# A change to a kernel

A Trainium2 kernel in raw Bass. Each change is traced through the code before it is run; then its result is given, and at the end why.

## The inputs

From the reference program:

~~~python
D_MODEL = 1024
BATCH = 1
SEQ = 1024
DEPTH = 1
MIX_WIDTH = D_MODEL
PLE_DIM = 256
DA_WIDTH = MIX_WIDTH // 2
DA_HEADS = 4
DA_V_DIM = DA_WIDTH // DA_HEADS
DA_HEAD_DIM = DA_V_DIM // 2
ROT_DIM = DA_HEAD_DIM // 4
ROPE_THETA = 500000.0
Q_BLOCK = 128
HG_WIDTH = MIX_WIDTH - DA_WIDTH
HG_HEADS = 4
HG_KEY_DIM = HG_WIDTH // HG_HEADS
HG_VAL_DIM = HG_WIDTH // HG_HEADS
CHUNK = 64
D_FF = 2816
CONV_WIDTH = 3
EPS = 1e-6
IN_SPLIT_SIZES = (
    DA_HEADS * 2 * DA_HEAD_DIM,
    DA_HEADS * 2 * DA_HEAD_DIM,
    DA_HEADS * DA_V_DIM,
    HG_HEADS * HG_KEY_DIM,
    HG_HEADS * HG_KEY_DIM,
    HG_HEADS * HG_KEY_DIM,
    HG_HEADS * HG_VAL_DIM,
    HG_HEADS * HG_VAL_DIM,
)
IN_COLS = sum(IN_SPLIT_SIZES)
IN_SPLIT_POINTS = tuple(int(c) for c in np.cumsum(IN_SPLIT_SIZES)[:-1])
HEAD_DIM = 64
CONV_HEADS = 4
ATTN_HEADS = 8
SGU_HEADS = 4
CONV_W = CONV_HEADS * HEAD_DIM
ATTN_W = ATTN_HEADS * HEAD_DIM
SGU_W = SGU_HEADS * HEAD_DIM
D_MIX = CONV_W + ATTN_W + SGU_W
def setup_inputs(seed=0):
    out = dict(first_inputs(seed))
    for name, value in second_inputs(seed + 1).items():
        if name != "x":
            out[name + "_2"] = value
    return out
def setup_inputs(seed=0):
    import zlib
    import numpy as np
    out = dict(_drawn_inputs(seed))
    spreads = {}
    factors = {'lam_q1': 64.0,
     'hg_lb_gamma': 3.104,
     'ffn_conv_b': 5.149,
     'norm_ple_g': 6.537,
     'q_norm_g_2': 5.144,
     'k_norm_g_2': 7.132,
     'sgu_norm_g_2': 6.376,
     'sgu_b_2': 4.696,
     'norm3_g_2': 36.358}
    for name, (base, spread) in spreads.items():
        noise = np.random.default_rng([zlib.crc32(name.encode()), seed]).standard_normal(out[name].shape)
        drawn = base * np.exp(spread * noise) if base else spread * noise
        out[name] = jnp.asarray(drawn.astype(out[name].dtype))
    for name, factor in factors.items():
        out[name] = (out[name] * factor).astype(out[name].dtype)
    return out
~~~

## The kernel

This version passes the check below. Parts that the changes do not touch are left out, as marked.

~~~python
import itertools
from contextlib import ExitStack
import numpy as np
import concourse.bass as bass
from concourse import mybir
F32 = mybir.dt.float32
F32R = mybir.dt.float32r
I32 = mybir.dt.int32
ALU = mybir.AluOpType
ACT = mybir.ActivationFunctionType
AX_X = mybir.AxisListType.X
P = 128
T = 1024
HALF = 512
KT = 8
# ... lines 16 to 75 left out
B_OF = ("T4", "T1", "T3", "B11", "T2", "B21", "B22")
# ... lines 77 to 91 left out
class Plan:
    def __init__(self, turn, n_pairs, depths, prior, orders):
        self.turn, self.n_pairs = turn, n_pairs
        m0 = [sum(depths[:g]) for g in range(len(depths))]
        self.groups = [list(range(m, m + d)) for m, d in zip(m0, depths)]
# ... lines 97 to 108 left out
        self.index = {kind: n for n, kind in enumerate(self.kinds)}
        self.depth_of = {m: jj for ms in self.groups for jj, m in enumerate(ms)}
        self.group_of = {m: g for g, ms in enumerate(self.groups) for m in ms}
        self.slot = [[o for first, o in orders if n >= first][-1][n % 4] for n in range(self.entries)]
        self.before = [max([m for m in range(n) if self.slot[m] == self.slot[n]], default=None)
                       for n in range(self.entries)]
# ... lines 115 to 120 left out
        for g, ms in enumerate(self.groups):
# ... lines 122 to 152 left out
        for ms in self.groups:
            for jj, m in enumerate(ms):
# ... lines 155 to 190 left out
SEGS = [seg for j in range(KT) for seg in
# ... lines 192 to 200 left out
def da_slots(h):
# ... lines 202 to 204 left out
    return [[steps.pop(0) for _ in range(n)] for n in (1, 1, 0) + (1, 2, 1) * (KT - 1) + (1, 1, 0)]
# ... lines 206 to 212 left out
def hg_slots(h):
    steps = filling(*hg_fill(h), 1)[0]
    counts = (5, 6, 3, 3, 2, 3, 2, 4, 2, 1, 2, 1, 2, 3, 2, 2, 2, 3)
    slots = [[steps.pop(0) for _ in range(n)] for n in counts]
    return slots
def out_fill():
    steps = filling(U_OUT, KT, 1, HEADS, 0, 51)[0]
    counts = (2, 5, 4, 3, 3, 3, 3, 3, 3, 3, 3, 3, 2, 3, 2, 2, 2, 2)
    return [[steps.pop(0) for _ in range(n)] for n in counts]
# ... lines 222 to 227 left out
def sb_slots(p):
# ... lines 229 to 233 left out
    return [[steps.pop(0) for _ in range(m)] for m in counts]
S_SUM = 13
def bass_two_blocks(nc, io):
    ctx = ExitStack()
    with ctx:
        def at(name, cols, off, dt=F32, parts=P):
            shape = [parts, *cols] if isinstance(cols, tuple) else [parts, cols]
            return nc.alloc_sbuf_tensor_at(name, shape, dt, offset=SBUF_BASE + off)
        def sem(name):
            return ctx.enter_context(nc.semaphore(name))
        KB = 1024
# ... lines 245 to 263 left out
        VEC_END = CST + 928 + (4 * NVEC + 31) // 32 * 32
        der = at("der", NDER, VEC_END)
        SM_END = VEC_END + (4 * NDER + 31) // 32 * 32
        rows = at("rows", (2, 16), SM_END)
        dsum = at("dsum", (2, 2, KT), SM_END + 128)
        rsm = at("rsm", P, SM_END + 256)
        guard = at("guard", P, SM_END + 256 + 512)
        one = cst[:, 0:1]
        invf = cst[:, 4:5]
        lower_rows, upper_rows = cst[:, 72:104], cst[:, 56:88]
        heads = (cst[:, 24:56], cst[:, 8:40])
        S0 = 64 * KB
        spread = at("spread", T, -15 * KB)
        spread_g = at("spread_g", T, (64 + 48) * KB)
        xpart = [at(f"part{k}", T, (16 + 4 * k if k < 4 else 32 + 4 * k) * KB) for k in range(KT)]
        ma_hi = [at(f"ma_hi{k}", T, o * KB, F32R) for k, o in enumerate((-15, -11, -7, 64))]
        ma_lo = [at(f"ma_lo{k}", T, (128 + 4 * k) * KB, F32R) for k in range(HEADS)]
        mg_hi = [at(f"mg_hi{k}", T, S0 + o * KB, F32R) for k, o in enumerate((8, 12, 36, 52))]
        mg_lo = [at(f"mg_lo{k}", T, S0 + o * KB, F32R) for k, o in enumerate((4, 32, 48, 24))]
        dq = [at("dq_even", (2, T), S0), at("dq_odd", (2, T), 144 * KB)]
        dqs = [[at(f"dqs{m}_even", T, (152 + 4 * m) * KB, F32R) for m in range(2)],
# ... lines 285 to 292 stand in the diff
        de1 = at("de1", T, S0 + 24 * KB)
        dwt = at("dwt", (2, HALF), S0 + 32 * KB)
        cosm = at("cosm", T, S0 + 40 * KB)
        sinm = at("sinm", T, S0 + 44 * KB)
        ang = at("ang", T, S0 + 49 * KB)
        ang2 = at("ang2", 64, S0 + 53 * KB)
        ang0 = at("ang0", 64, S0 + 53 * KB + 256)
        angt = at("angt", 64, S0 + 53 * KB + 512)
        third_hi = at("third_hi", T, S0 + 24 * KB, F32R)
        third_lo = at("third_lo", T, S0 + 32 * KB, F32R)
        other_q = dvt[:, :, :].rearrange("p c e -> p (c e)")
        posi = at("posi", 64, S0 + 57 * KB, mybir.dt.int32)
        turn_ = [at("turn_sin", 64, S0 + 58 * KB), at("turn_cos", 64, S0 + 58 * KB + 256),
                 at("turn_neg", 64, S0 + 58 * KB + 512)]
        hq = [at("hq_even", T, S0), at("hq_odd", T, TMP)]
        hz = [[at("hzf_even", T, S0 + 4 * KB), at("hzb_even", T, S0 + 8 * KB)],
              [at("hzf_odd", T, TMP + 4 * KB), at("hzb_odd", T, TMP + 8256 + 4096)]]
        hv = at("hv", T, S0 + 12 * KB)
        hg = at("hg", T, S0 + 16 * KB)
        hvt = at("hvt", (KT, P), S0 + 20 * KB)
        hk = at("hk", (2, T), S0 + 24 * KB)
# ... lines 314 to 350 left out
        p_raw = [at(f"p_raw{k}", T, S0 + o * KB) for k, o in enumerate((32, 56))]
        e_hi = at("e_hi", (PT, T), S0 + 40 * KB, F32R)
        e_lo_ = [at(f"e_lo_{k}", T, S0 + o * KB, F32R) for k, o in enumerate((32, 56))]
# ... lines 354 to 358 left out
        class Operands:
            def __init__(self, name, places, squares, ring_at, stage_at, raw_at, sum_at):
                self.comb = [[at(f"{name}_comb{n}{j}", (4, HALF), pl[n] * KB, F32R) for n in range(2)]
                             for j, pl in enumerate(places)]
                self.stage = [at(f"{name}_stage{j}", (4, HALF), pl[1] * KB) for j, pl in enumerate(places)]
                self.lower = [[at(f"{name}_lower{n}{j}", T, pl[2 + n] * KB, F32R) for n in range(2)]
                              for j, pl in enumerate(places)]
                self.first = [[at(f"{name}_first{n}{j}", HALF, pl[4 + n] * KB, F32R) for n in range(2)]
                              for j, pl in enumerate(places)]
                self.square = [at(f"{name}_square{t}", T, squares[t] * KB) for t in range(2)]
                self.ring = [[at(f"{name}_ring{n}{r}", (3, HALF), o[n] * KB, F32R) for n in range(2)]
                             for r, o in enumerate(ring_at)]
                self.wait_ = [at(f"{name}_wait{r}", (3, HALF), o * KB) for r, o in enumerate(stage_at)]
                self.raw = [quarter] + [[at(f"{name}_raw{jj}{i}", HALF, o * KB)[:, :] for i, o in enumerate(os)]
                                        for jj, os in enumerate(raw_at)]
                self.sums = [asum, chunk] + [at(f"{name}_sum{jj}", HALF, o * KB) for jj, o in enumerate(sum_at)]
# ... lines 375 to 410 left out
        pieces = (slice(0, HALF), slice(HALF, HALF + HALF // 2), slice(HALF + HALF // 2, T))
        def ring(tile, r):
            return tile[:, r // 2, r % 2 * HALF:(r % 2 + 1) * HALF]
        ps = ctx.enter_context(nc.psum_tensor("ps", [P, 8, HALF], F32))
# ... lines 415 to 436 left out
        ss_ready = sem("ss_ready")
        ss_zero = sem("ss_zero")
        st_sum = sem("st_sum")
        st_var = sem("st_var")
        st_root = sem("st_root")
        st_inv = sem("st_inv")
        st_bc = sem("st_bc")
        fac_out = sem("fac_out")
        fac_in = sem("fac_in")
        qk_fac_out = sem("qk_fac_out")
        qk_fac_in = sem("qk_fac_in")
        guarded = sem("guarded")
        rstd_ready = sem("rstd_ready")
        dve_step = sem("dve_step")
        act_step = sem("act_step")
        x_done = sem("x_done")
        xf_ready = sem("xf_ready")
        pos_in = sem("pos_in")
        pool_step = sem("pool_step")
        ang_ready = sem("ang_ready")
        cs_ready = sem("cs_ready")
# ... lines 458 to 465 stand in the diff
        lam_exp = sem("lam_exp")
        swapped = sem("swapped")
        qk_ready = sem("qk_ready")
        v_tr = sem("v_tr")
        v_ready = sem("v_ready")
        scored = sem("scored")
        max_ready = sem("max_ready")
        exp_done = sem("exp_done")
        w_ready = sem("w_ready")
        w_tr = sem("w_tr")
        wt_ready = sem("wt_ready")
        o_mm = sem("o_mm")
        o_half = sem("o_half")
        o_out = sem("o_out")
        o_sq = sem("o_sq")
        mix_ready = sem("mix_ready")
        hmask_in = sem("hmask_in")
        sig_done = sem("sig_done")
        ksum_ready = sem("ksum_ready")
        q_first = sem("q_first")
        k_decayed = sem("k_decayed")
# ... lines 487 to 554 left out
        qk_high = sem("qk_high")
# ... lines 556 to 561 left out
        def _(sp_):
# ... lines 563 to 575 left out
            for n, order in enumerate((2, 0, 1)):
                sp_.wait_ge(cs_ready, n + 1)
                sp_.dma_start(rope[order].rearrange("f (b t) -> (f b) t", t=64), turn_[order][:, :]
                              ).then_inc(cs_out, 16)
            sp_.wait_ge(cs_clear, 3)
            sp_.wait_ge(cs_out, 48)
            for n, m, r in ((2, sinm, 0), (0, sinm, 8), (2, sinm, 64), (0, sinm, 72), (1, cosm, 0),
                            (1, cosm, 8), (1, cosm, 64), (1, cosm, 72)):
                sp_.dma_start(m[r:r + 8, :], rope[n]).then_inc(cs_in, 16)
            sp_.wait_ge(acc_free, half_no(U_DA, 1))
            for r in (0, 64):
                sp_.dma_start(ang[r:r + 8, :], dq[0][r + 8:r + 16, 1, :]).then_inc(swapped, 16)
                sp_.dma_start(ang[r + 8:r + 16, :], dq[0][r:r + 8, 1, :]).then_inc(swapped, 16)
            def swap_rows(h, i):
                t = 1 - i
                sp_.wait_ge(acc_free, half_no(U_DA + 3 * h + i, 1))
                if i:
                    sp_.wait_ge(qk_ready, 2 * h + 1)
                elif h > 1:
                    sp_.wait_ge(st_sum, N_DA + h - 1)
                else:
                    sp_.wait_ge(qk_ready, 2)
                for r in (0, 64):
                    sp_.dma_start(ang[r:r + 8, :], dq[h % 2][r + 8:r + 16, t, :]).then_inc(swap_dma, 16)
# ... lines 600 to 609 stand in the diff
                sp_.dma_start(factors[i], rsm[0:P:16, :]).then_inc(fac_out, 16)
                sp_.wait_ge(fac_out, 16 * (i + 1))
                sp_.wait_ge(mix_ready, i)
                if i >= HEADS:
                    sp_.wait_ge(decayed, 14 * (i - HEADS + 1))
                sp_.dma_start((spread_g if i >= HEADS else spread)[:, :], factors[i].rearrange("(o c) t -> o (c t)", o=1).to_broadcast([P, T])
                              ).then_inc(fac_in, 16)
            for u in range(5, 7):
                load_mix(u)
            for h in range(1, HEADS):
                swap_rows(h, 0)
                load_mix(U_DA + 3 * h + 4)
                if h > 1:
                    spread_factors(N_DA + h - 2)
                swap_rows(h, 1)
                load_mix(U_DA + 3 * h + 5)
                pad_queries(h)
                load_mix(U_DA + 3 * h + 6)
            spread_factors(N_DA + HEADS - 2)
            def weights(name, u0, n, cols=(T, T), first=0, skip=0):
                src = io[name]
# ... lines 631 to 736 left out
            def feed_forward_weights(ff, of, first, second, p_name, emb_name, u0):
# ... lines 738 to 763 left out
                for g, ms in enumerate(ff.groups):
# ... lines 765 to 784 left out
                        src = qk_factors[p - 1, :, 2 * t + hh, :].rearrange("(o r) c -> o r c", o=1)
                        sp_.dma_start(spread_qk[64 * hh:64 * hh + 64, t, :].rearrange("p (r c) -> p r c", r=4),
                                      src.to_broadcast([64, 4, T // 4])).then_inc(qk_fac_in, 16)
            for u in range(U_SB, U_OUT2):
                p, t = divmod(u - U_SB, 3)
                if t == 2 and 2 <= p <= HEADS:
                    spread_qk_factors(p - 1)
                sp_.wait_ge(w_split, u - 1)
                sp_.dma_start(w_raw[:, u % 2, :], io["w_mix2"][u - U_SB]).then_inc(w_in[u % 2], 16)
            weights("w_out2", U_OUT2, KT)
            feed_forward_weights(FF2, of2, "w_f1", "w_f2", "p2", "w_ple2", U_PLE2)
            weights("w_ple2", U_PLE2, KT, first=1, skip=NE)
            sp_.wait_ge(x_done, 2 * KT + 2)
            sp_.dma_start(io["out"][:, KT - 1, pieces[2]], x[:, KT - 1, pieces[2]]).then_inc(out_done, 16)
            sp_.wait_ge(out_done, 16 * (KT + 2))
        @block.gpsimd
        def _(pool):
            pool.memset(der[:, DER["zero"]:DER["zero"] + 1], 0.0).then_inc(der_ready, 1)
            pool.wait_ge(der_ready, 1)
            zero = der[:, DER["zero"]:DER["zero"] + 1]
            pool.memset(sinm[:, :], 0.0).then_inc(cs_clear, 1)
# ... lines 806 to 813 stand in the diff
                        if calm:
                            pool.wait_ge(w_ready, calm[0])
                        pool.wait_ge(w_in[s], 16 * (turn + 1))
                        pool.wait_ge(acc_full, half_no(u - 2, 1))
                        nc.gpsimd.tensor_tensor(w_hi[:, s, 0:cols[s]], w_raw[:, s, 0:cols[s]],
                                                zero.to_broadcast([P, cols[s]]), ALU.add).then_inc(w_hi_done, 1)
                    pool.wait_ge(w_hi_done, u + 1)
                    if calm:
                        pool.wait_ge(w_ready, calm[1])
                    nc.gpsimd.tensor_tensor(w_lo[:, s, 0:cols[s]], w_raw[:, s, 0:cols[s]],
                                            w_hi[:, s, 0:cols[s]].bitcast(F32), ALU.subtract).then_inc(w_split, 1)
                if u0 == 0:
                    for u in range(n, U_HG + 5):
                        one_unit(u, u % 2, u // 2, False, da_calm(u) if u > 5 else None)
                else:
                    with pool.Fori(0, n // 2, 1) as i:
                        for s in range(2):
                            one_unit(u0 + 2 * i + s, s, u0 // 2 + i, False)
            def split_ahead(u):
                s = u % 2
                pool.wait_ge(w_in[s], 16 * (u // 2 + 1))
# ... lines 835 to 948 left out
            def step(ins):
                ins.then_inc(pool_step, 1)
                pool_steps[0] += 1
                pool.wait_ge(pool_step, pool_steps[0])
            def table(n, off):
# ... lines 954 to 960 left out
                for source, part in zip((a, dst, dst), TURN):
# ... lines 962 to 965 left out
            def first_low(u, hi, lo):
                pool.wait_ge(w_hi_done, u + 1)
                nc.gpsimd.tensor_tensor(lo, w_raw[:, u % 2, :], hi.bitcast(F32), ALU.subtract).then_inc(w_split, 1)
# ... lines 969 to 990 left out
        def _(pe):
            mm = nc.tensor.matmul
            def k_step(u, hf, k, s, hi, lo, nk, bank=None, free=None, at_=None):
# ... lines 994 to 1001 left out
                cols = slice(hf * HALF, hf * HALF + HALF)
                wh, wl = w_hi[:, s, k * P:(k + 1) * P], w_lo[:, s, k * P:(k + 1) * P]
                mm(ps[:, bank, :], wh, hi[:, k, cols], start=(n == 0), stop=False)
                mm(ps[:, bank, :], wh, lo[:, k, cols], start=False, stop=False)
                last = mm(ps[:, bank, :], wl, hi[:, k, cols], start=False, stop=(n == nk - 1))
# ... lines 1007 to 1009 left out
            def gemm_half(u, hf, s, hi, lo, nk, wait_k=None, first=0, end=None):
                for k in range(first, nk if end is None else end):
                    if wait_k:
                        wait_k(k)
                    k_step(u, hf, k, s, hi, lo, nk)
# ... lines 1015 to 1017 left out
            def fill_out(slot):
                for u, hf, k in slot:
# ... lines 1020 to 1029 left out
                    cols = slice(hf * HALF, hf * HALF + HALF)
                    wh, wl = w_hi[:, u % 2, k * P:(k + 1) * P], w_lo[:, u % 2, k * P:(k + 1) * P]
                    mm(out, wh, ma_hi[k][:, cols], start=(k == 0), stop=False)
                    mm(out, wh, ma_lo[k][:, cols], start=False, stop=False)
                    last = mm(out, wl, ma_hi[k][:, cols], start=False, stop=(k == HEADS - 1))
                    if k == HEADS - 1:
                        last.then_inc(acc_full, 1)
            def gated_half(u, hf, k):
# ... lines 1038 to 1042 left out
                cols = slice(hf * HALF, hf * HALF + HALF)
                wh, wl = w_hi[:, u % 2, k * P:(k + 1) * P], w_lo[:, u % 2, k * P:(k + 1) * P]
                mm(ps[:, bank, :], wh, mg_hi[k][:, cols], start=(k == 0), stop=False)
                mm(ps[:, bank, :], wh, mg_lo[k][:, cols], start=False, stop=False)
                last = mm(ps[:, bank, :], wl, mg_hi[k][:, cols], start=False, stop=(k == HEADS - 1))
                if k == HEADS - 1:
                    last.then_inc(acc_full, 1)
            def gemm(u, s, hi, lo, nk, wait_k=None):
                gemm_half(u, 0, s, hi, lo, nk, wait_k)
                gemm_half(u, 1, s, hi, lo, nk)
            def gemm_loop(u0, n, hi, lo, nk, wait_k=None, first=0):
                with pe.Fori(first, n // 2, 1) as i:
                    for s in range(2):
                        gemm(u0 + 2 * i + s, s, hi, lo, nk, wait_k if s == 0 else None)
            def head_sums(bank=7):
                for g, src in enumerate((c_buf, ss)):
                    for r in range(4):
                        last = mm(ps[32 * r:32 * r + 32, bank, 0:256], heads[g], src[:, 256 * r:256 * r + 256],
                                  start=g == 0, stop=g == 1, skip_group_check=True)
                last.then_inc(st_sum, 1)
            def head_bcast(n):
                pe.wait_ge(st_inv, n + 1)
                for g, bank in enumerate((4, 2)):
                    for r in (0, 2, 1, 3):
                        rows_ = slice(64 * (r // 2), 64 * (r // 2) + 64)
                        for hh in range(2):
                            at_ = 32 * r + 16 * g + 8 * hh
                            last = mm(ps[64 * hh:64 * hh + 64, bank + r // 2, 256 * (r % 2):256 * (r % 2) + 256],
                                      ident[rows_, at_:at_ + 1].to_broadcast([64, 64]), hsm[rows_, :],
                                      start=True, stop=True)
                last.then_inc(st_bc, 1)
            def row_sums(*sources, first=0, more=False):
                for n, src in enumerate(sources):
                    ends = n + 1 == len(sources)
                    for half, ones in enumerate((lower_rows, upper_rows)):
                        for r in range(4):
                            c = 2 * r + half
                            last = mm(ps[32 * r:32 * r + 32, 7, first:first + P], ones, src[:, c * P:(c + 1) * P],
                                      start=half == 0 and n == 0, stop=half == 1 and ends and not more,
                                      skip_group_check=True)
                if more:
                    for r in range(4):
                        last = mm(ps[32 * r:32 * r + 32, 7, first:first + P], guard[:, 32 * r:32 * r + 32],
# ... lines 1086 to 1091 left out
            def row_bcast(n, bank, src=rsm):
                pe.wait_ge(st_inv, n + 1)
                for c in (0, 4, 1, 5, 2, 6, 3, 7):
                    rows_ = slice(64 * (c // 4), 64 * (c // 4) + 64)
                    last = mm(ps[:, bank + c // 4, (c % 4) * P:(c % 4 + 1) * P],
                              ident[rows_, 16 * c:16 * c + 1].to_broadcast([64, P]), src[rows_, :],
# ... lines 1098 to 1104 left out
            def product_step(ff, of, q, i, j, bank, start, stop, done):
                r = ff.place(ff.entry(q, i))
                w = slice(j * P, (j + 1) * P)
                wh, wl = ring(w_hi, r)[:, w], ring(w_lo, r)[:, w]
                hi, lo = of.block(B_OF[i], j, 0), of.block(B_OF[i], j, 1)
                mm(ps[:, bank, :], wh, hi, start=start, stop=False, skip_group_check=True)
                mm(ps[:, bank, :], wh, lo, start=False, stop=False, skip_group_check=True)
                last = mm(ps[:, bank, :], wl, hi, start=False, stop=stop, skip_group_check=True)
# ... lines 1113 to 1131 left out
            def downward(ff, of, g, at_):
# ... lines 1133 to 1141 left out
                for jj, m in enumerate(ms):
# ... lines 1143 to 1145 left out
                    hi, lo = (of.ring[n % 3][t][:, jj, :] for t in range(2))
                    for c in range(4):
# ... lines 1148 to 1150 left out
                        w = slice(c * P, (c + 1) * P)
                        wh, wl = ring(w_hi, r)[:, w], ring(w_lo, r)[:, w]
                        ends = jj == len(ms) - 1
                        mm(out, wh, hi, start=(jj == 0 and at_ in (0, 1, 4, 5)), stop=False, skip_group_check=True)
                        mm(out, wh, lo, start=False, stop=False, skip_group_check=True)
                        last = mm(out, wl, hi, start=False, stop=(ends and at_ not in (0, 1, 4)),
# ... lines 1157 to 1159 left out
            def embed(ff, v):
                n = ff.pair0 + ff.n_pairs - 1
                for h in range(2):
                    r = ff.place(ff.emb_entry(v, h))
                    pe.wait_ge(e_lo, ff.emb_entry(v, h) + 1)
                    for t in range(2):
                        for hf in range(2):
# ... lines 1167 to 1175 left out
                            c = slice(hf * HALF, (hf + 1) * HALF)
                            out = ps[:, ff.emb_bank(e), :]
                            w = [slice((PT * t + k) * P, (PT * t + k + 1) * P) for k in range(PT)]
                            for k in range(PT):
                                if e == 0:
                                    pe.wait_ge(p_hi, 2 * ff.turn + k + 1)
                                mm(out, ring(w_lo, r)[:, w[k]], e_hi[:, k, c], start=(k == 0), stop=False)
                                mm(out, ring(w_hi, r)[:, w[k]], e_hi[:, k, c], start=False, stop=False)
                            for k in range(PT):
                                if e == 0:
                                    pe.wait_ge(p_lo, 2 * ff.turn + k + 1)
                                last = mm(out, ring(w_hi, r)[:, w[k]], e_lo_[k][:, c], start=False,
# ... lines 1188 to 1228 left out
            def first_steps(u, k, free=None):
                def pair(hf, i):
                    t = slice(hf * HALF, (hf + 1) * HALF)
                    w = slice(k * P, (k + 1) * P)
                    mm(ps[:, 2 * u + hf, :], (w_hi, w_hi, w_lo)[i][:, u, w], (a_hi, a_lo, a_hi)[i][:, k, t],
# ... lines 1234 to 1244 left out
            def third_step(hf, k):
                cols, w = slice(hf * HALF, hf * HALF + HALF), slice(k * P, (k + 1) * P)
                out = ps[:, (4, 7)[hf], :]
                mm(out, third_hi[:, w], a_hi[:, k, cols], start=(k == 0), stop=False)
                mm(out, third_hi[:, w], a_lo[:, k, cols], start=False, stop=False)
                last = mm(out, third_lo[:, w], a_hi[:, k, cols], start=False, stop=(k == KT - 1))
# ... lines 1251 to 1262 left out
                else:
                    second_step(k - 1)
            pe.wait_ge(param_in, 32)
            pe.wait_ge(ss_ready, KT)
            row_sums(ss)
            second_step(KT - 1)
            pe.wait_ge(w_split, U_DA + 3)
            for k in range(2):
                third_step(0, k)
            row_bcast(N_MIX, 5)
            for hf in range(2):
                for k in range(0 if hf else 2, KT):
                    third_step(hf, k)
            pe.wait_ge(lam_ready, 1)
            pe.wait_ge(rstd_ready, 1)
            mm(ps[:, 5, 0:2], one[0:64, :].to_broadcast([64, P]), der[0:64, DER["lamp"]:DER["lamp"] + 2],
               start=True, stop=True).then_inc(lam_mm, 1)
            def scores(h, qt, m):
                g = KT * h + qt
                t = slice(qt * P, (qt + 1) * P)
                if g:
                    pe.wait_ge(exp_done, 2 * (g - 1) + m + 1)
# ... lines 1285 to 1294 stand in the diff
                if g or r:
                    pe.wait_ge(wt_ready, 2 * g + r)
                for c in range(4):
                    last = nc.tensor.transpose(ps[:, 6, c * P:(c + 1) * P],
                                               de0[:, g % 2, (4 * r + c) * P:(4 * r + c + 1) * P],
                                               ident[:, :])
                last.then_inc(w_tr, 1)
            def weigh(h, qt, r):
                g = KT * h + qt
                if qt == 4 and r == 0:
                    pe.wait_ge(o_out, 2 * h + 1)
                pe.wait_ge(wt_ready, 2 * g + r + 1)
                for c in range(4):
                    last = mm(ps[:, 7, (qt % 4) * P:(qt % 4 + 1) * P], dvt[:, 4 * r + c, :],
                              dwt[:, r, c * P:(c + 1) * P], start=(r == 0 and c == 0), stop=(r == 1 and c == 3))
                last.then_inc(o_mm if r else o_half, 1)
            def values_turned(h):
                pe.wait_ge(acc_free, half_no(U_DA + 3 * h + 2, 1))
                pe.wait_ge(exp_done, 2 * KT * h)
                transposes(dv, 4, v_tr)
            for hf in range(2):
                for k in range(KT):
                    k_step(U_DA + 3, hf, k, 1, a_hi, a_lo, KT, hf, half_no(U_DA, 1))
            pe.wait_ge(lam_exp, 1)
            values_turned(0)
# ... lines 1320 to 1326 stand in the diff
                    scores(h, qt, 0)
                    fill(slots[3 * qt])
                    if qt == 0:
                        if h:
                            values_turned(h)
                        fill(slots[1])
                        pe.wait_ge(v_ready, h + 1)
                        scores(h, 0, 1)
                        if h:
                            da_sums(h - 1)
                        fill(slots[2])
                        continue
                    scores(h, qt, 1)
                    turn_weights(h, qt - 1, 0)
                    if qt > 1:
                        weigh(h, qt - 2, 1)
                    fill(slots[3 * qt + 1])
                    turn_weights(h, qt - 1, 1)
                    weigh(h, qt - 1, 0)
                    fill(slots[3 * qt + 2])
                turn_weights(h, KT - 1, 0)
# ... lines 1348 to 1354 left out
            for h in range(HEADS):
# ... lines 1356 to 1369 left out
                for c in range(KT):
                    last = mm(ps[:, 4 + c // 4, (c % 4) * P:(c % 4 + 1) * P], hatt[:, c * P:(c + 1) * P],
# ... lines 1372 to 1376 left out
                for l in range(LEVELS):
                    for g in range(2):
# ... lines 1379 to 1384 left out
                        for c in range(4 * g, 4 * g + 4):
                            for b in range(0, P, size):
                                last = mm(ps[b:b + size, (4, 2)[l % 2] + g, (c % 4) * P + b:(c % 4) * P + b + size],
# ... lines 1388 to 1392 left out
                for d in range(2):
# ... lines 1394 to 1403 left out
                    for c in range(KT):
                        last = mm(ps[:, 4 + c // 4, (c % 4) * P:(c % 4 + 1) * P], hkd[:, c, :],
# ... lines 1406 to 1412 left out
                for c in range(KT):
                    t = slice(c * P, (c + 1) * P)
# ... lines 1415 to 1419 left out
                    for n, (lhs, rhs) in enumerate(parts):
                        last = mm(ps[:, 6 + c // 4, (c % 4) * P:(c % 4 + 1) * P], lhs, rhs,
# ... lines 1422 to 1442 left out
            def embedding(n, q0, h0, u0, turn):
                if not turn:
                    pe.wait_ge(e_out, KT + 6)
                for at_, k in enumerate(KFIN):
# ... lines 1447 to 1498 left out
            def logits(p, n):
                j, k0, w, _ = SEGS[n]
                s = NSEG * p + n
                for hh in range(2):
                    if s >= 2:
                        pe.wait_ge(sa_done, 2 * (s - 2) + hh + 1)
                    r = slice(64 * hh, 64 * hh + 64)
                    mm(ps[:, 2 + 2 * (s % 2) + hh, 0:w], sk[p % 2][r, 0, j * P:(j + 1) * P],
# ... lines 1507 to 1516 left out
            def values(p, n):
# ... lines 1518 to 1522 left out
                for b in range(w // P):
                    for hh in range(2):
                        r = slice(64 * hh, 64 * hh + 64)
                        last = mm(ps[r, 7, (j % 4) * P:(j % 4 + 1) * P], svt[:, k0 // P + b, r],
# ... lines 1527 to 1586 left out
            def gate_mix(j):
# ... lines 1588 to 1590 left out
                for hh in range(2):
                    for c in range(KT):
                        last = mm(ps[:, 4 + 2 * hh + c // 4, (c % 4) * P:(c % 4 + 1) * P], gvt[:, j, c, :],
# ... lines 1594 to 1637 left out
        def _(dve):
# ... lines 1639 to 1642 left out
            def step(ins):
                ins.then_inc(dve_step, 1)
                steps[0] += 1
                dve.wait_ge(dve_step, steps[0])
# ... lines 1647 to 1726 left out
                    tt(ss[:, :], sq[:, 0, 0:T], sq[:, 1, 0:T], ALU.add).then_inc(ss_ready, 2)
                else:
                    dve.wait_ge(ss_ready, k)
                    tt(ss[:, :], ss[:, :], sq[:, k % 2, 0:T], ALU.add).then_inc(ss_ready, 1)
            dve.wait_ge(vec_in, 16)
            first_low(0)
            dve.wait_ge(w_hi_done, 1)
            tt(w_lo[:, 0, :], w_raw[:, 0, :], w_hi[:, 0, :].bitcast(F32), ALU.subtract).then_inc(w_split, 1)
            first_low(1)
            first_low(2)
            angles()
            first_sum(1)
            for k in range(3, KT):
                first_low(k)
                first_sum(k - 1)
            first_sum(KT - 1)
            row_inverse(N_MIX, 1.0 / T)
            products()
            dve.wait_ge(rstd_ready, 1)
            leave(U_DA, dq[0][:, 1, :])
            leave(U_DA + 1, dq[0][:, 0, :], 0, 2)
# ... lines 1748 to 1754 stand in the diff
                ts(rows[:, m, 1:2], rows[:, m, 0:1], -0.125, None, ALU.mult).then_inc(max_ready, 1)
            def combine(h, qt):
                g = KT * h + qt
                r = g % 2
                dve.wait_ge(exp_done, 2 * g + 2)
                step(nc.vector.reciprocal(rows[:, r, 5:6], dsum[:, h % 2, 1, qt:qt + 1]))
                step(stt(rows[:, r, 6:7], rows[:, r, 5:6], dcol("neg_lam"), dsum[:, h % 2, 0, qt:qt + 1],
                         ALU.mult, ALU.mult))
                stt(de0[:, r, :], de1[:, :], rows[:, r, 6:7], de0[:, r, :], ALU.mult,
                    ALU.add).then_inc(w_ready, 1)
            def turn_first(t):
                dve.wait_ge(acc_free, half_no(U_DA + 1 - t, 1))
                tt(de0[0:80, t, :], dq[0][0:80, t, :], cosm[0:80, :], ALU.mult).then_inc(dve_step, 1)
                steps[0] += 1
            def rotate_first(t):
                other = ang[0:80, :] if t else other_q[0:80, :]
                dve.wait_ge(swapped if t else swap_dma, 64)
                step(tt(other, other, sinm[0:80, :], ALU.mult))
                tt(dq[0][0:80, t, :], de0[0:80, t, :], other, ALU.add).then_inc(qk_ready, 1)
                dve.wait_ge(qk_ready, 2 - t)
            def rotate(h, t, part):
                qk, other = dq[h % 2][0:80, t, :], ang[0:80, :]
                if part == 0:
                    dve.wait_ge(swap_dma, 64 * (2 * h + 1 - t))
                    step(tt(other, other, sinm[0:80, :], ALU.mult))
                elif part == 1:
                    step(tt(qk, qk, cosm[0:80, :], ALU.mult))
                else:
                    tt(qk, qk, other, ALU.add).then_inc(qk_ready, 1)
# ... lines 1784 to 1792 stand in the diff
                dve.wait_ge(fac_in, 16 * (h + 1))
                stt(mix[:, h, :], mix[:, h, :], dcol("subln"), spread[:, :], ALU.mult,
                    ALU.mult).then_inc(mix_ready, 1)
            turn_first(1)
            turn_first(0)
            leave_half(U_DA + 2, 0, dv[:, :], 4)
            dve.wait_ge(dve_step, steps[0])
            rotate_first(1)
            rotate_first(0)
            for t in (1, 0):
                for m in range(2):
                    low(0, t, m)
            leave_half(U_DA + 2, 1, dv[:, :], 7)
            bounds()
            leave(U_DA + 3, dq[1][:, 1, :])
            for h in range(HEADS):
                u_next = da_fill(h)[0]
                slots = da_slots(h)
                if h + 1 < HEADS:
                    next_ = [dq[(h + 1) % 2][:, 0, :], dv[:, :], dq[h % 2][:, 1, :] if h + 2 < HEADS else hq[0][:, :]]
                else:
# ... lines 1814 to 1858 left out
            def mix_low(k, lo, hi):
                dve.wait_ge(f_hi, F_MIX + k + 1)
                tt(lo[:, :], mix[:, k, :], hi[:, :].bitcast(F32), ALU.subtract).then_inc(f_lo, 1)
            def add_part(slot):
                for u, hf in finished(slot, HEADS):
                    k, c = u - U_OUT, slice(hf * HALF, (hf + 1) * HALF)
# ... lines 1865 to 1871 left out
            for h in range(HEADS):
# ... lines 1873 to 1894 left out
                for d in range(2):
# ... lines 1896 to 1901 left out
                    ins = tt(hqd[:, 1 - d, :], hqh[:, :], hf_[:, d, :], ALU.mult)
                ins.then_inc(q_first, 1)
# ... lines 1904 to 1970 left out
                for d in range(2):
# ... lines 1972 to 1976 left out
                    for a, c in zip(order[:-1], order[1:]):
                        kv = ps[:, 4 + a // 4, (a % 4) * P:(a % 4 + 1) * P]
                        dst = hk[:, d, c * P:(c + 1) * P]
                        if a == order[0]:
                            ins = nc.vector.tensor_copy(dst, kv)
                        else:
                            ins = stt(dst, hk[:, d, a * P:(a + 1) * P],
                                      far[:, first + KT * d + a:first + KT * d + a + 1], kv, ALU.mult, ALU.add)
                        if c == order[-1]:
                            ins.then_inc(state_ready, 1)
                        else:
                            step(ins)
# ... lines 1989 to 2003 left out
            def add_to_x(u, k, old=None, bank=0):
                for hf in range(2):
                    c = slice(hf * HALF, (hf + 1) * HALF)
# ... lines 2007 to 2112 left out
            def block_low(ff, of, n):
                g = n // 7
                if g < len(ff.groups):
                    d = len(ff.groups[g])
                    hi, lo = of.ring[n % 3]
                    dve.wait_ge(block_hi, ff.block0 + n + 1)
                    tt(lo[:, 0:d, :], of.wait_[n % 2][:, 0:d, :], hi[:, 0:d, :].bitcast(F32),
# ... lines 2120 to 2125 left out
            def downs(ff, of, h, gain):
# ... lines 2127 to 2134 left out
                for g in range(len(ff.groups)):
                    for at_ in range(7):
                        if g + 1 == len(ff.groups) and at_ == 6:
                            for j in range(2):
                                r = slice(2 * j, 2 * j + 2)
# ... lines 2140 to 2142 left out
                            for j in range(2):
                                r = slice(2 * j, 2 * j + 2)
# ... lines 2145 to 2200 left out
            def gated_tile(q):
# ... lines 2202 to 2219 left out
                ins = tt(uv[:, 1, :], upper if q else uv[:, 1, :], rstd[:, HALF:T], ALU.mult)
                if q:
                    step(ins)
                else:
                    ins.then_inc(gated, 1)
# ... lines 2225 to 2227 left out
                if q in (2, 4, 6, 8):
                    differences(slice(q // 2 - 1, q // 2))
# ... lines 2230 to 2251 left out
            def embedding(u0, turn, rs):
# ... lines 2253 to 2257 left out
                for k in range(KT - 1 if turn else KT):
# ... lines 2259 to 2266 left out
                    for hf in range(2):
                        c = slice(hf * HALF, (hf + 1) * HALF)
                        dve.wait_ge(pg_sig, 2 * (KT * turn + k) + hf + 1)
                        ins = tt(c_buf[:, c], emb[k][:, c], pad_a[:, 0, c], ALU.mult)
                        if hf == 0:
                            ins.then_inc(dve_step, 1)
                            steps[0] += 1
                        else:
                            step(ins)
# ... lines 2276 to 2323 left out
            def remains(p, n, hh):
                _, _, w, masked = SEGS[n]
# ... lines 2326 to 2335 left out
            def weights(p, n, hh):
                _, _, w, masked = SEGS[n]
# ... lines 2338 to 2353 left out
            for t, gain in enumerate((dcol("qn"), col("kn"))):
# ... lines 2355 to 2357 left out
            for p in range(HEADS):
# ... lines 2359 to 2364 left out
                for n in range(NSEG + 1):
# ... lines 2366 to 2375 left out
                    if p + 1 < HEADS and n == NSEG - 1:
                        dve.wait_ge(qk_fac_in, 64 * (p + 1))
                        for t, gain in enumerate((dcol("qn"), col("kn"))):
# ... lines 2379 to 2389 left out
            def gate_bias(j):
                dve.wait_ge(gs_mm, j + 1)
                for hh in range(2):
                    r = slice(64 * hh, 64 * hh + 64)
# ... lines 2394 to 2454 left out
            for q in range(FF2.n_pairs):
                if q in (2, 3):
                    differences(slice(2 * q - 4, 2 * q - 2))
# ... lines 2458 to 2465 left out
        def _(act):
            def av(out, in_, f, **kw):
                return nc.scalar.activation(out, in_, f, **kw)
            steps = [0]
            def step(ins):
                ins.then_inc(act_step, 1)
                steps[0] += 1
                act.wait_ge(act_step, steps[0])
# ... lines 2474 to 2543 left out
            for r in (0, 64):
                act.dma_start(other_q[r:r + 8, :], dq[0][r + 8:r + 16, 0, :]).then_inc(swap_dma, 16)
                act.dma_start(other_q[r + 8:r + 16, :], dq[0][r:r + 8, 0, :]).then_inc(swap_dma, 16)
# ... lines 2547 to 2561 left out
                av(dwt[:, r, :], ps[:, 6, :], ACT.Copy).then_inc(wt_ready, 1)
                if r == 0 and qt == 4:
                    output_half(h, 0)
            def output_half(h, hf):
                act.wait_ge(o_mm, KT * h + 4 * hf + 4)
                av(mix[:, h, hf * HALF:(hf + 1) * HALF], ps[:, 7, :], ACT.Copy).then_inc(o_out, 1)
            def high_q(h, m):
                act.wait_ge(qk_ready, 2 * h + 2)
                r = slice(64 * m, 64 * m + 64)
                av(dqs[h % 2][m][r, :], dq[h % 2][r, 0, :], ACT.Copy).then_inc(qk_high, 1)
            def high_k(h, m):
                act.wait_ge(qk_ready, 2 * h + 1)
                r, o = slice(64 * m, 64 * m + 64), slice(64 * (1 - m), 64 * (1 - m) + 64)
                if h:
                    av(dkk[h % 2][m][o, :], dq[h % 2][r, 1, :], ACT.Copy)
                av(dkk[h % 2][m][r, :], dq[h % 2][r, 1, :], ACT.Copy).then_inc(qk_high, 1)
            def value_rows(h):
                act.wait_ge(v_tr, h + 1)
                if h:
                    act.wait_ge(o_mm, KT * h)
                av(dvt[:, :, :], banks(4).rearrange("p (c e) -> p c e", c=KT), ACT.Copy).then_inc(v_ready, 1)
            for m in range(2):
# ... lines 2584 to 2597 stand in the diff
                    if qt == 1:
                        turned(h, 0, 0)
                    for m in range(2):
                        exps(h, qt, m)
                        if qt > 1 or qt and m:
                            turned(h, qt - 1, m)
                    if qt == 1 and h:
                        row_sqrt(N_DA + h - 1)
                    if qt in (3, 4) and h + 1 < HEADS:
                        high_k(h + 1, qt - 3)
                    elif qt in (5, 6) and h + 1 < HEADS:
                        high_q(h + 1, qt - 5)
                turned(h, KT - 1, 0)
                turned(h, KT - 1, 1)
                if h + 1 < HEADS:
                    act.wait_ge(qk_ready, 2 * h + 4)
                output_half(h, 1)
                act.wait_ge(o_out, 2 * h + 2)
                if h:
                    act.wait_ge(st_sum, N_DA + h)
                av(ang[:, :], mix[:, h, :], ACT.Square).then_inc(o_sq, 1)
            act.dma_start(hmask[:, :, :], io["hmask"]).then_inc(hmask_in, 16)
            def mix_high(k, hi):
                act.wait_ge(mix_ready, max(k + 1, HEADS))
                av(hi[:, :], mix[:, k, :], ACT.Copy).then_inc(f_hi, 1)
# ... lines 2623 to 2705 left out
            def combined_high(of, which, jj):
# ... lines 2707 to 2710 left out
                for n, name in enumerate(("T1", "T2", "T3", "T4")):
# ... lines 2712 to 2790 left out
            def feed_forward(ff, of, n_stat, first_part, second_part):
# ... lines 2792 to 2833 left out
                for g, ms in enumerate(ff.groups):
                    for at_, i in enumerate(DORD):
# ... lines 2836 to 2907 left out
            def embedding(u0, turn, n):
                row_sqrt(n)
                keep_rstd(n, 2 if turn else 5)
                for k in range(KT - 1 if turn else KT):
                    for hf in range(2):
                        c = slice(hf * HALF, (hf + 1) * HALF)
# ... lines 2914 to 2961 left out
            def out_rows(p, n):
                j, _, _, masked = SEGS[n]
                if j % 4 == 3 and (j < 4 or not masked):
                    act.wait_ge(so_mm, 2 * (NSEG * p + n) + 2)
                    c = slice(j // 4 * HALF, (j // 4 + 1) * HALF)
# ... lines 2967 to 3053 left out
            for n, c in enumerate(pieces):
# ... lines 3055 to 3083 left out
def kernel(**inputs):
# ... lines 3085 to 3114 left out
    for j, name in enumerate(("lam_q1", "lam_k1", "lam_q2", "lam_k2")):
# ... lines 3116 to 3151 left out
~~~

## The check

Each version is built for the chip and then run in the instruction-level simulator with its race detector on. The run must end, and the outputs must be finite and agree with the reference within bounds. A version can fail by a data race, a semaphore race, a deadlock, NaN or inf, wrong values, a read of memory that it has not written, or a refusal by the build. The simulator fills memory that was never written with NaN and refuses most reads of bytes that still belong to an earlier tile.

## Change 1, to the kernel above

~~~diff
--- before.py
+++ after.py
@@ -285,8 +285,11 @@
                [at(f"dqs{m}_odd", T, TMP + 8256 + 4096 * m, F32R) for m in range(2)]]
         dkk = [[at(f"dkk{m}_even", T, S0 + (53 + 4 * m) * KB, F32R) for m in range(2)],
                [at(f"dkk{m}_odd", T, TMP + 4096 * m, F32R) for m in range(2)]]
-        dkl = [at("dkl_even", T, S0 + 4 * KB, F32R), at("dkl_odd", T, 148 * KB, F32R)]
-        dqz = [at("dqz0", T, S0 + 28 * KB, F32R), at("dqz1", T, S0 + 36 * KB, F32R)]
+        dkl = [[at(f"dkl{m}_{n}", HALF, o + 2 * m * KB, F32R) for m in range(2)]
+               for n, o in (("even", S0 + 4 * KB), ("odd", 148 * KB))]
+        dqc = [at("dqc0", T, S0 + 28 * KB, F32R), at("dqc1", T, S0 + 36 * KB, F32R)]
+        def map_rows(m):
+            return slice(64 * m, 64 * m + 64), slice(64 * (1 - m), 64 * (1 - m) + 64)
         dv = at("dv", T, S0 + 8 * KB)
         dvt = at("dvt", (KT, P), S0 + 12 * KB)
         de0 = at("de0", (2, T), S0 + 16 * KB)
@@ -458,8 +461,7 @@
         cs_clear = sem("cs_clear")
         cs_out = sem("cs_out")
         cs_in = sem("cs_in")
-        z_clear = sem("z_clear")
-        z_in = sem("z_in")
+        copied_in = sem("copied_in")
         swap_dma = sem("swap_dma")
         der_ready = sem("der_ready")
         lam_mm = sem("lam_mm")
@@ -600,10 +602,10 @@
                     sp_.dma_start(ang[r + 8:r + 16, :], dq[h % 2][r:r + 8, t, :]).then_inc(swap_dma, 16)
             def pad_queries(h):
                 sp_.wait_ge(qk_high, 4 * h + 4)
-                sp_.wait_ge(scored, 2 * KT * h)
+                sp_.wait_ge(scored, 4 * KT * h)
                 for m in range(2):
-                    r = slice(64 * m, 64 * m + 64)
-                    sp_.dma_start(dqz[m][r, :].bitcast(F32), dqs[h % 2][m][r, :].bitcast(F32)).then_inc(z_in, 16)
+                    r, o = map_rows(m)
+                    sp_.dma_start(dqc[m][o, :].bitcast(F32), dqs[h % 2][m][r, :].bitcast(F32)).then_inc(copied_in, 16)
             def spread_factors(n):
                 i = SPREAD.index(n)
                 sp_.wait_ge(st_inv, n + 1)
@@ -806,8 +808,6 @@
             pool.memset(cosm[:, :], 1.0).then_inc(cs_clear, 1)
             pool.memset(ang[:, :], 0.0).then_inc(cs_clear, 1)
             pool.memset(other_q, 0.0).then_inc(cs_clear, 1)
-            for m in range(2):
-                pool.memset(dqz[m][:, :].bitcast(F32), 0.0).then_inc(z_clear, 1)
             def split(u0, n, cols=(T, T)):
                 def one_unit(u, s, turn, high_there, calm=None):
                     if not high_there:
@@ -1285,10 +1285,9 @@
                 for hf in range(2):
                     mm(ps[:, 2 + 2 * m + hf, :], dqs[h % 2][m][:, t], dkk[h % 2][m][:, hf * HALF:(hf + 1) * HALF],
                        start=True, stop=False)
-                for hf in range(2):
-                    last = mm(ps[:, 2 + 2 * m + hf, :], dqz[m][:, t], dkl[h % 2][:, hf * HALF:(hf + 1) * HALF],
-                              start=False, stop=True)
-                last.then_inc(scored, 1)
+                for hf, r, q in zip(range(2), map_rows(m), (dqs[h % 2][m], dqc[m])):
+                    last = mm(ps[:, 2 + 2 * m + hf, :], q[r, t], dkl[h % 2][m][r, :], start=False, stop=True)
+                    last.then_inc(scored, 1)
             def turn_weights(h, qt, r):
                 g = KT * h + qt
                 pe.wait_ge(w_ready, g + 1)
@@ -1320,7 +1319,7 @@
             for h in range(HEADS):
                 slots = da_slots(h)
                 pe.wait_ge(qk_low, 2 * h + 2)
-                pe.wait_ge(z_in, 32 * (h + 1))
+                pe.wait_ge(copied_in, 32 * (h + 1))
                 if h == 0:
                     pe.wait_ge(qk_ready, 2)
                 for qt in range(KT):
@@ -1748,7 +1747,7 @@
             dve.wait_ge(cs_in, 128)
             def row_max(h, qt, m):
                 g = KT * h + qt
-                dve.wait_ge(scored, 2 * g + m + 1)
+                dve.wait_ge(scored, 4 * g + 2 * m + 2)
                 step(nc.vector.reduce_max(rows[:, m, 0:1], banks(2 + 2 * m), AX_X))
                 if g:
                     dve.wait_ge(exp_done, 2 * (g - 1) + m + 1)
@@ -1784,9 +1783,14 @@
                     dve.wait_ge(qk_ready, 2 * h + 2 - t)
             def low(h, t, m):
                 dve.wait_ge(qk_high, 4 * h + 2 * (1 - t) + m + 1)
-                r, o = slice(64 * m, 64 * m + 64), slice(64 * (1 - m), 64 * (1 - m) + 64)
+                r, o = map_rows(m)
                 hi = (dkk if t else dqs)[h % 2][m][r, :].bitcast(F32)
-                ins = tt(dkl[h % 2][r, :] if t else dqs[h % 2][m][o, :], dq[h % 2][r, t, :], hi, ALU.subtract)
+                if t:
+                    for hf, rows_ in enumerate((r, o)):
+                        c = slice(hf * HALF, (hf + 1) * HALF)
+                        ins = tt(dkl[h % 2][m][rows_, :], dq[h % 2][r, 1, c], hi[:, c], ALU.subtract)
+                else:
+                    ins = tt(dqs[h % 2][m][o, :], dq[h % 2][r, 0, :], hi, ALU.subtract)
                 if m:
                     ins.then_inc(qk_low, 1)
             def da_norm(h):
@@ -2584,14 +2588,13 @@
                 high_k(0, m)
             for m in range(2):
                 high_q(0, m)
-            act.wait_ge(z_clear, 2)
             for m in range(2):
                 r, o = slice(64 * m, 64 * m + 64), slice(64 * (1 - m), 64 * (1 - m) + 64)
                 act.wait_ge(qk_high, m + 1)
                 av(dkk[0][m][o, :], dkk[0][m][r, :].bitcast(F32), ACT.Copy)
             for m in range(2):
-                r = slice(64 * m, 64 * m + 64)
-                av(dqz[m][r, :], dq[0][r, 0, :], ACT.Copy).then_inc(z_in, 16)
+                r, o = map_rows(m)
+                av(dqc[m][o, :], dq[0][r, 0, :], ACT.Copy).then_inc(copied_in, 16)
             for h in range(HEADS):
                 value_rows(h)
                 for qt in range(KT):
~~~

### Trace

**Step 1. Hunks in order.**
- Allocation: `dkl` becomes two HALF-wide tiles per parity, at `S0 + 4 KB` and `S0 + 6 KB` (even) and at 148 and 150 KB (odd). `dqz` is renamed `dqc` at the same bytes, and `map_rows(m)` gives `(r, o)`.
- Semaphores: `z_clear` and `z_in` go, `copied_in` comes.
- SP `pad_queries`: waits `scored` at `4 * KT * h`, and the DMA now writes `dqc[m][o, :]`.
- GpSimd: the zero memsets of `dqz` go.
- PE `scores`: the low products become K=64 matmuls, one per half, into banks 2+2m and 3+2m. Each increments `scored`.
- PE loop: waits `copied_in` at `32 * (h + 1)`.
- DVE `row_max`: waits `scored` at `4 * g + 2 * m + 2`.
- DVE `low`: for t=1, two subtractions per map into `dkl[m]` on rows r and then rows o.
- ACT: the `z_clear` wait goes, and the copies write `dqc[m][o, :]` from `dq[0][r, 0, :]`.

**Step 2. Algebra of the new low product.** For m=0, `r` = 0:64 and `o` = 64:128. Half 0 multiplies `dqs[0][0:64]` (q high) by `dkl[0][0:64]`, intended as k low of columns 0:512. Half 1 multiplies `dqc[0][64:128]` (a copy of q high) by `dkl[0][64:128]`, intended as k low of columns 512:1024, moved to the other partitions. Together these give q_hi·k_lo for both halves, and each operand pair shares its partitions. The intent is sound if the contents arrive.

**Step 3. Do the two K=64 matmuls clash in PSUM?** They sit in row tiles 0 and 64. The Trainium skill's PSUM page warns that different row tiles must not write one bank at the same time. Here half 0 goes to bank 2+2m and half 1 to bank 3+2m, so each row tile has its own bank. `start=False` accumulates onto the `start=True` product of the same bank. No clash.

**Step 4. `scored` counts.** Each `scores` call adds 2, so a (h, qt) pair adds 4. At g=0, m=0 the wait is 2; at m=1 it is 4. At g=9, m=1 the total after the call is 40, and the wait is 36+2+2 = 40. The last, g=31, m=1, waits 124+4 = 128, and 32·4 = 128. `pad_queries(1)` waits 32, which is all of head 0; `pad_queries(3)` waits 96. Any other wait on `scored` would lie in lines left out. The printed counts agree.

**Step 5. `copied_in` and `dqc`.** At h=0 two ACT copies give 32, and each later head's two DMAs add 32, so head 3 waits 128 and gets 128. Only rows o of `dqc` are read by PE (`dqc[m]` with slice `map_rows(m)[1]`), and only rows o are written. Is the dropped memset still needed? No, since rows r are never read. The ACT copies take `dq[0][r, 0, :]` after `high_q`, which waited `qk_ready` 2. This part holds.

**Step 6. Where do the bytes of `dkl` lie?** `dq_even` is `(2, T)` fp32 at `S0`, that is 8 KB: q in `S0..S0+4 KB`, k in `S0+4..S0+8 KB`. The even `dkl` tiles are at `S0+4 KB` and `S0+6 KB`, 2 KB each. So `dkl[0][0]` is exactly `dq[0][:, 1, 0:512]` and `dkl[0][1]` is exactly `dq[0][:, 1, 512:1024]`. The odd pair does the same: `dq_odd` is at 144 KB, its k plane at 148..152 KB, and `dkl` sits at 148 and 150. Before the change, the subtraction was in place on the same rows and columns: `dkl[r, :]` over `dq[r, 1, :]`. Does the new placement remain in place?

**Step 7. `low(0, 1, 0)` by hand.** r = 0:64, o = 64:128.
- hf=0 writes rows 0:64, columns 0:512 of the k plane, reading the same bytes: in place.
- hf=1 writes `dkl[0][0][64:128]`, which is `dq[0][64:128, 1, 0:512]`, reading rows 0:64, columns 512:1024.

The second write lands on the raw k of map 1, columns 0:512. Who still needs those bytes?

**Step 8. The ACT reader.** `high_k(0, 1)` runs `av(dkk[0][1][64:128], dq[0][64:128, 1, :], ACT.Copy).then_inc(qk_high, 1)`, the second increment. `low(0, 1, 0)` waits only `qk_high` at `4*0 + 2*0 + 0 + 1` = 1, which is met by `high_k(0, 0)`. The loop `for t in (1, 0): for m in range(2): low(0, t, m)` places nothing between that wait and the write except the hf=0 subtraction. Could an earlier DVE wait cover it? `rotate_first(0)` waits `qk_ready` 2, a DVE increment, and says nothing of ACT's read. So the DVE write of `dq[0][64:128, 1, 0:512]` and the ACT read of the same bytes are unordered. In the old code, low of map 0 touched rows 0:64 only, so a wait of 1 was enough.

**Step 9. DVE against itself.** `low(0, 1, 1)` has r = 64:128.
- Its hf=0 reads `dq[0][64:128, 1, 0:512]`, just overwritten by step 7, and writes `dkl[0][1][64:128]`, that is `dq[0][64:128, 1, 512:1024]`.
- Its hf=1 then reads those very bytes, `dq[0][64:128, 1, 512:1024]`, as raw k.

No `step` or wait stands between hf=0 and hf=1. The Trainium skill's Vector engine page states that the pipeline drain does not make a same-engine read-after-write safe, so this pair is unordered too.

**Step 10. Values under a benign order.** Even fully serialised, map 1's k low for columns 0:512 would be map 0's low part minus map 1's high k, an error about the size of k itself. Its columns 512:1024 would subtract the high part from a wrong residue. Map 1's scores would then be wrong. The same happens for every head, because both parities alias.

**Step 11. Remaining checks.** `dkk` and `dqs` keep their own bytes, and for t=0 `low` still writes `dqs[...][o]` as before. Shapes match: [64, 128] stationary, [64, 512] moving. The two SBUF inputs of each subtraction both start at row r, so they share a quadrant; the output alone is shifted. No build refusal follows from the printed lines.

**Step 12. Forecast.** Two faults share one cause, the new cross-row use of `dkl` over the k plane of `dq`. The first met is the unordered DVE write against ACT's `high_k(0, 1)` read at head 0, followed by the DVE read-after-write in `low(0, 1, 1)`. Neither ordering is provided on any schedule, so the race detector should report a data race. Wrong values would follow if the race were not reported.

Verdict before the run: it fails with a data race (chance of passing: 3 in 100).

### Result

The version failed with a data race.

~~~text
RaceCondition: Single-core race (core 0)
WRITE(dkl0_even_107) without proper synchronization with prior op READ(dq_even_97) which is Activation instruction #38, but this WRITE is only synchronized with Activation instructions through #37.
Prior Instruction I-24171 : ACT Activation wait:S[qk_ready]>=1 out=[dt.float32r@dkk1_even_104_set+65536:[[1024, 64], [1, 1024]]] in=[dt.float32@dq_even_97_set+132096:[[2048, 64], [1, 1024]], 0, 1, 0] func=ActivationFunctionType.Copy  update:S[qk_high]++1
Current Instruction I-18703 : DVE TensorTensor out=[dt.float32r@dkl0_even_107_set+32768:[[512, 64], [1, 512]]] in=[dt.float32@dq_even_97_set+1536:[[2048, 64], [1, 512]], dt.float32@dkk0_even_103_set+512:[[1024, 64], [1, 512]]] op=AluOpType.subtract 
~~~

## Trying a fix

Steps 6 to 9 found this. `dkl0_even` is columns 0:512 of the k plane, and I-18703 writes its rows 64:128 while I-24171 (#38) may still read them; DVE is synchronized only through #37. A longer wait would leave step 9's overwrite. Moved halves need other bytes: rows r of `dqc` are unused.

~~~diff
--- before.py
+++ after.py
@@ -286,9 +286,13 @@
         dkk = [[at(f"dkk{m}_even", T, S0 + (53 + 4 * m) * KB, F32R) for m in range(2)],
                [at(f"dkk{m}_odd", T, TMP + 4096 * m, F32R) for m in range(2)]]
-        dkl = [[at(f"dkl{m}_{n}", HALF, o + 2 * m * KB, F32R) for m in range(2)]
-               for n, o in (("even", S0 + 4 * KB), ("odd", 148 * KB))]
+        dkl = [at("dkl_even", HALF, S0 + 4 * KB, F32R), at("dkl_odd", HALF, 148 * KB, F32R)]
         dqc = [at("dqc0", T, S0 + 28 * KB, F32R), at("dqc1", T, S0 + 36 * KB, F32R)]
         def map_rows(m):
             return slice(64 * m, 64 * m + 64), slice(64 * (1 - m), 64 * (1 - m) + 64)
+        def key_low(h, m, hf):
+            rows_ = map_rows(m)[hf]
+            if hf:
+                return dqc[1 - m][rows_, h % 2 * HALF:(h % 2 + 1) * HALF]
+            return dkl[h % 2][rows_, :]
         dv = at("dv", T, S0 + 8 * KB)
         dvt = at("dvt", (KT, P), S0 + 12 * KB)
@@ -1287,5 +1291,5 @@
                        start=True, stop=False)
                 for hf, r, q in zip(range(2), map_rows(m), (dqs[h % 2][m], dqc[m])):
-                    last = mm(ps[:, 2 + 2 * m + hf, :], q[r, t], dkl[h % 2][m][r, :], start=False, stop=True)
+                    last = mm(ps[:, 2 + 2 * m + hf, :], q[r, t], key_low(h, m, hf), start=False, stop=True)
                     last.then_inc(scored, 1)
             def turn_weights(h, qt, r):
@@ -1787,7 +1791,7 @@
                 hi = (dkk if t else dqs)[h % 2][m][r, :].bitcast(F32)
                 if t:
-                    for hf, rows_ in enumerate((r, o)):
+                    for hf in range(2):
                         c = slice(hf * HALF, (hf + 1) * HALF)
-                        ins = tt(dkl[h % 2][m][rows_, :], dq[h % 2][r, 1, c], hi[:, c], ALU.subtract)
+                        ins = tt(key_low(h, m, hf), dq[h % 2][r, 1, c], hi[:, c], ALU.subtract)
                 else:
                     ins = tt(dqs[h % 2][m][o, :], dq[h % 2][r, 0, :], hi, ALU.subtract)
~~~

Half 0 is again subtracted in place on its own rows. Half 1 goes to rows o of `dqc[1 - m]`, which no query copy touches; its two column halves serve the two head parities. No space is added. Reuse two heads later follows the DVE's `scored` waits in `row_max`, and `qk_low` still follows the last subtraction. The remaining risk is a left-out user of these bytes, though the old `dqz` held all their rows, or a simulator objection to the row tiles. Chance of passing: 86 in 100.

The patched version passed the check.

The run confirms that the reported race is gone and that nothing else stops this check; the patched version was not run on a chip. The patch cures the fault: raw k is overwritten only in place, and no wait is added. Both row tiles and the dropped memsets stay, so no part of the change is given up. The printed lines show no other place to mend. The two column halves by head parity were not tested apart. That their reuse two heads later follows the `scored` waits rests on the place of the later calls of `low`, which is in left-out lines; the printed code alone does not show it, and the race detector reported nothing there.

## Why change 1 failed

The rule comes from the code: a write into a tile laid over its own source needs the other readers of the bytes it covers to be done, and no later step may still need the old values. Before the change `low` for t=1 wrote only the rows and columns that it had just read, so each map's own `qk_high` count was enough. A chip is harmed too: nothing orders the two engines, and even in a kind order map 1's raw k is destroyed before its own subtraction (not run).

The trace in hindsight. Steps 6 to 8 decided it and name the reported pair exactly. Step 9's "this pair is unordered too" is false for the chip by the Vector engine page's held model: the second write starts in quadrant 0 after an output in quadrant 2, so it waits for earlier Vector instructions. Step 12's "Neither ordering is provided on any schedule" repeats it. Whether the checker objects there is not run. The overwrite in step 9 is real; the patched version lacks it, since half 0 of each map is again subtracted in place on its own rows and half 1 goes to rows of `dqc` that hold no query copy. The counts in steps 4 and 5 recompute, and the patched version passes with them unchanged. Step 10's wrong values were not run; its "every head" rests on the printed aliasing, with the later calls of `low` left out.

To carry over. When an in-place result is moved to other partitions while its tile still overlays the source, list every reader of the newly covered rows, and check that the writer's wait covers the last of them and that no later subtraction still needs those bytes.
